# A change to a kernel

A Trainium2 kernel in raw Bass. Each change is traced through the code before it is run; then its result is given, and at the end why.

## The inputs

From the reference program:

~~~python
D_MODEL = 1024
BATCH = 1
SEQ = 1024
DEPTH = 1
DEC_BATCH = 8
DEC_SEQ = 16
PAST_LEN = 128
CHUNK = 64
MIX_WIDTH = D_MODEL
RMS_EPS = 1e-6
R_HEAD_DIM = 64
R_WIDTH = MIX_WIDTH // 2
R_HEADS = R_WIDTH // R_HEAD_DIM
R_DECAY_LORA = 64
R_AAA_LORA = 64
R_GATE_LORA = 160
P_RWKV = 3 * R_WIDTH + R_DECAY_LORA + R_AAA_LORA + R_GATE_LORA
R_SPLITS = (R_WIDTH, 2 * R_WIDTH, 3 * R_WIDTH, 3 * R_WIDTH + R_DECAY_LORA,
            3 * R_WIDTH + R_DECAY_LORA + R_AAA_LORA)
LN_X_EPS = 64e-5
L2_EPS = 1e-12
A_HEAD_DIM = 64
A_WIDTH = MIX_WIDTH - R_WIDTH
A_HEADS = A_WIDTH // A_HEAD_DIM
A_KV_HEADS = 2
A_GROUP = A_HEADS // A_KV_HEADS
A_KV_WIDTH = A_KV_HEADS * A_HEAD_DIM
A_SCALE = A_HEAD_DIM ** -0.5
WINDOW = 128
W_CHUNKS = WINDOW // CHUNK
BAND = (W_CHUNKS + 1) * CHUNK
P_TOTAL = P_RWKV + A_WIDTH + 2 * A_KV_WIDTH
PEER_HEADS = 8
PEER_QDIM = 256
PEER_HALF = PEER_QDIM // 2
N_KEYS = 128
N_EXPERTS = N_KEYS * N_KEYS
PEER_TOPK = 16
PEER_BLOCK = 256
~~~

The reference program's inputs, by name, type and shape:

~~~text
x_prompt: float32 [1, 1024, 1024]
x_sample: float32 [8, 16, 1024]
state_rwkv_shift: float32 [1, 8, 1, 1824]
state_rwkv_wkv: float32 [1, 8, 8, 64, 64]
cache_swa_k: float32 [1, 8, 128, 2, 64]
cache_swa_v: float32 [1, 8, 128, 2, 64]
norm_mix_g: float32 [1, 1024]
w_in: float32 [1, 1024, 2592]
rwkv_mu: float32 [1, 1824]
rwkv_w0: float32 [1, 512]
rwkv_w2: float32 [1, 64, 512]
rwkv_a0: float32 [1, 512]
rwkv_a2: float32 [1, 64, 512]
rwkv_g2: float32 [1, 160, 512]
rwkv_k_k: float32 [1, 512]
rwkv_k_a: float32 [1, 512]
rwkv_r_k: float32 [1, 8, 64]
rwkv_ln_w: float32 [1, 512]
rwkv_ln_b: float32 [1, 512]
attn_sinks: float32 [1, 8]
attn_out_g: float32 [1, 512]
w_out: float32 [1, 1024, 1024]
norm_ffn_g: float32 [1, 1024]
peer_w_q: float32 [1, 1024, 2048]
peer_key1: float32 [1, 128, 128]
peer_key2: float32 [1, 128, 128]
peer_down: float32 [1, 16384, 1024]
peer_up: float32 [1, 16384, 1024]
norm_final_g: float32 [1024]
~~~

## The kernel

This version passes the check below. Parts that the changes do not touch are left out, as marked.

~~~python
import math
from contextlib import ExitStack
import numpy as np
import concourse.bass as bass
from concourse import mybir
F32 = mybir.dt.float32
U32 = mybir.dt.uint32
ALU = mybir.AluOpType
ACT = mybir.ActivationFunctionType
AX = mybir.AxisListType
P = 128
D = 1024
SEQ = 1024
SAMPLES, STEPS = 8, 16
TOKENS = SEQ + SAMPLES * STEPS
TILES = TOKENS // P
PROMPT_TILES = SEQ // P
HEADS, HD = 8, 64
RW = HEADS * HD
LORA = 64
GLORA = 160
P_RWKV = 3 * RW + 2 * LORA + GLORA
Q0, K0, V0 = P_RWKV, P_RWKV + RW, P_RWKV + RW + 128
P_TOTAL = V0 + 128
KC = D // P
PAIRS = HEADS // 2
RMS_EPS = 1e-6
LN_EPS = 64e-5
L2_EPS = 1e-12
SCALE = HD ** -0.5
PGROUPS = 6
SPLIT_GROUP = 3
PG = P_TOTAL // PGROUPS
EXPERTS = 128 * 128
TOPK = 16
SLOTS = 8 * TOPK
MASK2, MASKN, IND, RC_COLS = 0, 256, 384, 392
TRI_X, TRI_I, TRI_S = MASK2, MASK2 + P, MASKN
DECAY = -math.exp(-0.5)
RKC, LNW, LNB, SINK = 0, RW, 2 * RW, 3 * RW
BC_COLS = 3 * RW + HEADS
NEG = -1e30
W0_ROW, A0_ROW, KK_ROW = 32, 64, 96
DVE_LINKS = 53
DVE_LINKS_SAMPLE = 62
ROUTE_LINKS = 37
END_LINKS = 4
class Signal:
    def __init__(self, ctx, nc, name, per=1, first=None):
        self.sem, self.per, self.first = ctx.enter_context(nc.semaphore(name)), per, first or per
    def due(self, t, k):
        return k if isinstance(t, int) and t == 0 else t * self.per + (self.first - self.per + k)
    def of(self, t):
        return self.first if isinstance(t, int) and t == 0 else self.per
class Link:
    def __init__(self, eng, ended, t):
        self.eng, self.ended, self.t, self.n = eng, ended, t, 0
    def __call__(self, ins):
        self.n += 1
        ins.then_inc(self.ended.sem, 1)
        self.eng.wait_ge(self.ended.sem, self.ended.due(self.t, self.n))
    def hold(self, ins, passed):
        self.n += 1
        ins.then_inc(self.ended.sem, 1)
        self.eng.wait_ge(self.ended.sem, self.ended.due(self.t, self.n)).then_inc(passed.sem, 1)
    def close(self):
        assert self.n == self.ended.of(self.t), (self.ended.sem, self.n, self.ended.of(self.t))
def row(vec):
    return vec.rearrange("(a n) -> a n", a=1)
def prepare(nc, A, C, W, spare, p_sample, ps):
    with ExitStack() as ctx:
        def sb(name, shape, dt=F32):
            return ctx.enter_context(nc.sbuf_tensor("pj_" + name, shape, dt))
        def signal(name, per=1):
            return Signal(ctx, nc, name, per)
# ... lines 76 to 108 left out
        def evacuations(g, odd):
            if g >= PGROUPS or g % 2 != odd:
                return []
            n = max(0, min(PG, P_RWKV - g * PG))
            return ([(p_sample[:, g * PG:g * PG + n], 0, g, n)] if n else []) + (
                [(pbuf[:, g * PG + n - P_RWKV:(g + 1) * PG - P_RWKV], n, g, PG - n)] if n < PG else [])
# ... lines 115 to 117 left out
            def load(j):
                if j >= 3:
                    sp.wait_ge(squared.sem, j - 2)
                    sp.wait_ge(transposed.sem, j - 2)
                sp.dma_start(x[:, j % 3, :], A["x"][x_row(j):x_row(j) + P, :]).then_inc(x_loaded[j % 3].sem, 16)
# ... lines 123 to 145 left out
        def _(pool):
            for n, z in enumerate(constant_zeros(C)):
                pool.memset(z, 0.0).then_inc(later_zeroed.sem, 1)
                pool.wait_ge(later_zeroed.sem, n + 1)
        @block.scalar
        def _(act):
            for j in range(TILES):
# ... lines 153 to 162 left out
                if j >= 2:
                    for out, at, g, n in evacuations(j - 2, 0):
                        act.wait_ge(proj_done.sem, max(g + 1, SPLIT_GROUP))
                        ins = act.activation(out, psP[:, g, at:at + n], ACT.Copy, scale=rstd[:, 0:1])
                    if evacuations(j - 2, 0):
                        ins.then_inc(act_evac.sem, 1)
        @block.vector
        def _(dve):
            dve.memset(zeros[:, :], 0.0).then_inc(zeroed.sem, 1)
            dve.wait_ge(const_loaded.sem, 32)
            for j in range(TILES):
# ... lines 174 to 185 left out
                if j >= 2:
                    for out, at, g, n in evacuations(j - 2, 1):
                        dve.wait_ge(proj_done.sem, max(g + 1, SPLIT_GROUP))
                        ins = dve.tensor_scalar(out, psP[:, g, at:at + n], rstd[:, 0:1], None, ALU.mult)
                    if evacuations(j - 2, 1):
# ... lines 191 to 194 left out
            def transposes(j):
                pe.wait_ge(x_loaded[j % 3].sem, 16 * (j // 3 + 1))
                if j:
                    pe.wait_ge(hT_ready.sem, 2 * j)
                for k in range(KC):
                    last = pe.transpose(psT[:, k, :], x[:, j % 3, k * P:(k + 1) * P], ident[:, :])
                last.then_inc(transposed.sem, 1)
            transposes(0)
            transposes(1)
            for g in range(PGROUPS):
                pe.wait_ge(w_in_loaded[g].sem, 16 * len(parts[g]))
                for k in range(KC):
                    last = pe.matmul(psP[:, g, 0:PG], hT_s[:, k, :], w_of(g, k), start=k == 0, stop=k == KC - 1)
                last.then_inc(proj_done.sem, 1)
                transposes(g + 2)
            transposes(TILES - 1)
CAND = [(0, 1, 0, 4), (1, 1, 0, 2), (2, 2, 0, 1),
        (0, 1, 4, 4), (1, 1, 2, 2), (2, 2, 1, 1), (4, 4, 0, 1),
        (0, 1, 8, 8), (1, 1, 4, 4), (2, 1, 2, 3), (3, 1, 2, 2), (4, 1, 1, 2), (5, 3, 1, 1), (8, 8, 0, 1)]
NCAND = sum(n * m for _, n, _, m in CAND)
RING = 12
DIAGS = 8
VECTOR_CREDIT = 8
WRING = 6
MARKS = 71
BEGIN, LAST, END = 6, 7, MARKS + 4
STAGES = ((6, 2, 0.2), (7, 4, 0.2),
          (16, 19, 0.7),
          (25, 14, 0.6),
          (28, 8, 0.3),
          (38, 21, 0.4),
          (42, 5, 0.7),
          (48, 14, 0.8),
          (59, 13, 0.0),
          (67, 13, 0.0),
          (71, 4, 0.2),
          (MARKS + 1, 1, 0.2), (MARKS + 2, 0, 0.2), (MARKS + 3, 5, 0.2), (END, 5, 0.2))
ADD_LAG, PE_LAG = 1, 2
FIRST = ((3, 3, 0.2), (5, 6, 0.2), (7, 6, 0.2), (16, 19, 0.7), (25, 14, 0.6), (28, 8, 0.3), (38, 21, 0.4), (42, 5, 0.7),
         (48, 12, 0.8), (59, 13, 0.0), (67, 10, 0.0), (71, 3, 0.2),
         (MARKS + 1, 1, 0.2), (MARKS + 2, 0, 0.2), (MARKS + 3, 3, 0.2), (END, 4, 0.2))
def stage_tables(stages, begin):
    upto, share, first, done = [0] * begin, {}, begin, 0
    for last, slots, on_vector in stages:
        for m in range(first, last + 1):
            upto.append(round(done + slots * (m - first + 1) / (last - first + 1)))
            share[m] = on_vector
        first, done = last + 1, done + slots
    assert done == SLOTS
    vector, owed = [], 0.0
    for s in range(SLOTS):
        mark = min(next(m for m, n in enumerate(upto) if n > s) + ADD_LAG, END)
        owed += share[mark]
        if owed >= 1.0:
            vector.append(s)
            owed -= 1.0
    return upto, vector, [s for s in range(SLOTS) if s not in vector]
TABLES = (stage_tables(FIRST, 1), stage_tables(STAGES, BEGIN))
slots_upto, on_vector, on_pe = ((lambda t, n=n: TABLES[min(t, 1)][n]) for n in range(3))
class Experts:
    def __init__(self, t, *work, last):
        self.table, self.work, self.last, self.mark, self.done = slots_upto(t), work, last, 0, [0] * len(work)
    def upto(self, mark, table=None):
        table = table or self.table
        while self.mark < mark:
            self.mark += 1
            for n, (run, lag) in enumerate(self.work):
                end = table[max(0, min(self.mark - lag, len(table) - 1))]
                if end > self.done[n]:
                    run(range(self.done[n], end))
                    self.done[n] = end
    def finish(self):
        self.upto(END + PE_LAG)
        assert all(n == SLOTS for n in self.done)
        self.last()
    def alone(self):
        table = [0] * BEGIN + list(range(1, SLOTS + 1))
        self.upto(len(table) - 1 + PE_LAG, table)
        self.last()
class Turn:
    def __init__(self, ahead, experts):
        self.ahead, self.experts, self.mark = ahead, experts, 0
    def upto(self, mark):
        while self.mark < mark:
            self.mark += 1
            if self.ahead and self.mark < BEGIN:
                self.ahead.upto(MARKS + self.mark)
            if self.ahead and self.mark == BEGIN:
                self.ahead.upto(END + PE_LAG)
            if self.ahead and self.mark == LAST:
                self.ahead.finish()
            self.experts.upto(self.mark)
PROJECTIONS = PROMPT_TILES * PGROUPS
SPLITS = PROMPT_TILES * -(-P_RWKV // PG)
PROJECTION_STAGES = ((1, 3), (2, 1), (4, 0), (7, 3), (16, 6), (25, 6), (28, 3), (38, 9), (48, 4), (60, 8), (MARKS, 5))
def projection_table():
    upto, first, done = [0], 1, 0
    for last, parts in PROJECTION_STAGES:
        upto += [round(done + parts * (m - first + 1) / (last - first + 1)) for m in range(first, last + 1)]
        first, done = last + 1, done + parts
    assert done == PROJECTIONS
    return upto
PROJECTIONS_UPTO = projection_table()
PROJECTION_ALONE = [19 <= next(m for m, n in enumerate(PROJECTIONS_UPTO) if n > i) <= 28 for i in range(PROJECTIONS)]
PROJECTION_BANK = [7 if PROJECTION_ALONE[i] else 6 + i % 2 for i in range(PROJECTIONS)]
assert any(PROJECTION_ALONE)
class Projections:
    def __init__(self, run, lag):
        self.run, self.lag, self.done = run, lag, 0
    def upto(self, mark):
        end = max(self.done, PROJECTIONS_UPTO[max(min(mark, 1), mark - self.lag)])
        self.run(range(self.done, end))
        self.done = end
    def finish(self):
        self.upto(MARKS + self.lag)
class Alone:
    def upto(self, mark):
        pass
def constants(nc, ctx):
    sb = lambda name, shape: ctx.enter_context(nc.sbuf_tensor("cn_" + name, shape, F32))
    return {
# ... lines 316 to 321 left out
        "g2b": sb("g2b", [P, RW]),
        "keysT": sb("keysT", [P, 2, P]),
        "iota": sb("iota", [P, NCAND]),
        "out_g": sb("out_g", [P, RW // P]), "norm_ffn": sb("norm_ffn", [P, D]),
    }
def constant_loads(A, C):
    loads = [(C["ident2"][:, :], A["ident2"]), (C["rc"][:, :], A["rc"][1]),
# ... lines 329 to 331 left out
             (C["g2b"][KK_ROW:KK_ROW + 1, :], row(A["k_k"])),
             (C["keysT"][:, 0, :], A["key1T"]), (C["keysT"][:, 1, :], A["key2T"]),
             (C["iota"][:, :], row(A["iota"]).to_broadcast([P, NCAND])), (C["out_g"][:, :], A["out_g_col"]),
             (C["norm_ffn"][:, :], row(A["norm_ffn"]).to_broadcast([P, D]))]
# ... lines 336 to 339 left out
def constant_zeros(C):
    return (C["w2a2"][0:LORA, RW:], C["w2a2"][LORA:P, 0:RW])
def mix_and_route(nc, A, C):
    with ExitStack() as ctx:
        def sb(name, shape, dt=F32):
            return ctx.enter_context(nc.sbuf_tensor("mx_" + name, shape, dt))
        def flag(name, per=1, first=None):
            return Signal(ctx, nc, name, per, first)
        ident, ident2, rc, bc, w2a2, g2a, g2b, keysT, iota = (C[n] for n in (
            "ident", "ident2", "rc", "bc", "w2a2", "g2a", "g2b", "keysT", "iota"))
        p_cur = sb("p_cur", [P, HEADS * P + RW])
        xs = sb("xs", [P, P_RWKV])
# ... lines 352 to 356 left out
        bonus = sb("bonus", [P, HEADS])
        fac = sb("fac", [P, 4, RW])
        bk = sb("bk", [P, 2, RW])
        arT = sb("arT", [P, PAIRS, 2 * P])
# ... lines 361 to 364 left out
        S = sb("S", [P, PAIRS, HD])
        ast = sb("ast", [P, 8, HEADS])
        best = sb("best", [P, 8, TOPK])
        gates = sb("gate", [P, 2, 8, TOPK])
        expert = sb("expert", [P, 2, SLOTS], U32)
        acc = sb("acc", [P, 4, D])
        stat = sb("stat", [P, 4])
        def part(buf, at, shape):
            names = "abcd"[:len(buf.shape) - 1]
            flat = buf[tuple([slice(None)] * len(buf.shape))]
            if len(buf.shape) > 2:
                flat = flat.rearrange(f"p {' '.join(names)} -> p ({' '.join(names)})")
            n = math.prod(shape)
            flat = flat[:, at:at + n]
            if len(shape) == 2:
                flat = flat.rearrange("p (a b) -> p a b", b=shape[1])
            if len(shape) == 3:
                flat = flat.rearrange("p (a b c) -> p a b c", b=shape[1], c=shape[2])
            return flat
        bT, kT = bkT[:, 0, :, :], bkT[:, 1, :, :]
        x2_of, tn_of = (lambda t: acc[:, 2 * (t % 2), :]), (lambda t: acc[:, 2 * (t % 2) + 1, :])
        pw, pwT = part(ex, 0, (2, HEADS, P)), part(fac, 0, (2, HEADS, P))
        X = part(p_cur, 0, (HEADS, P))
        rpT = part(p_cur, HEADS * P, (PAIRS, P))
        mu, p_kept, p_sample = part(ex, 0, (P_RWKV,)), part(ex, 0, (P_RWKV,)), part(fac, 0, (P_RWKV,))
        q_rows = sa[:, 1, :]
        kac = part(arT, 0, (RW,))
        cat = part(sa, 0, (D,))
        kk, k2, work2, work = (part(pqb, n * RW, (RW,)) for n in range(4))
        G, H = (part(pqk, n * D, (4, PAIRS, HD)) for n in range(2))
        qT = part(pqb, 2 * RW, (PAIRS, P))
        out_g = C["out_g"]
        lora = part(fac, 0, (2 * LORA + GLORA,))
        big = part(pqb, 0, (16, P))
        gain = C["norm_ffn"][:, :]
        s12 = part(pqk, 0, (16, P))
        aT = part(arT, 0, (KC, P))
        wring = [part(buf, at, (D,)) for buf, at in ((ex, 0), (ex, D), (fac, 0), (fac, D), (p_cur, 0), (xs, 0))]
        candb, cidx = part(pqk, 0, (8, NCAND)), part(pqk, 8 * NCAND, (8, NCAND))
        v16, i16f, f16 = (part(fac, n * 256, (16, TOPK)) for n in range(3))
        i16 = i16f.bitcast(U32)
        pos, posf, expf = (part(fac, 768 + n * 128, (8, TOPK)) for n in range(3))
        pos = pos.bitcast(U32)
        gsum = part(fac, 1160, (2, 8))
        cand = part(fac, 1280, (8, NCAND))
        ps = ctx.enter_context(nc.psum_tensor("mx_ps", [P, 8, 512], F32))
        bank = lambda n: ps[:, n, :]
        banks = lambda n, m: ps[:, n:n + m, :].rearrange("p b n -> p (b n)")
        ones = lambda at: loraT[at:at + 1, 2 * P:3 * P]
        v_of = lambda h: xs[:, 2 * RW + h * HD:2 * RW + (h + 1) * HD]
        GB = (0, 1, 4, 5)
        consts = flag("mix_consts")
        copied = flag("copied")
        ones_ready = flag("ones_ready")
        late_consts = flag("late_consts")
        tile_end = flag("mix_tile_end", 3, 4)
        p_in = flag("p_in", 16)
        prev_in = flag("prev_in", 16)
        prev_fix = flag("prev_fix")
        prev_rest = flag("prev_rest")
        vec_in = flag("vec_in", 16, 16 * 2)
        q_in = flag("q_in", 16)
        kv_in = flag("kv_in", 16)
        kv_in2 = flag("kv_in2")
        mask_in = flag("mask_in", 16)
        xs_ready = flag("xs_ready")
        lora_in = flag("lora_in")
# ... lines 432 to 496 left out
        q_out = flag("q_out", 4)
        q_ready = flag("q_ready", 4)
        sco_out = flag("sco_out", 4)
        sco_ready = flag("sco_ready", 4)
        smax_in = flag("smax_in")
        sexp = flag("sexp")
        route_link = flag("route_dve_link", ROUTE_LINKS)
        passed = flag("dve_passed")
        handed = flag("handed")
        row_in = [flag(f"row_in{r}", 16) for r in range(RING)]
# ... lines 507 to 521 left out
        def rows_sync(sp, src):
            sp.dma_start(xs[:, :], A["p_moved"][bass.ds(src, P), :]).then_inc(prev_in.sem, 16)
            sp.dma_start(p_kept, A["p_kept"][bass.ds(src, P), :]).then_inc(p_in.sem, 16)
            sp.dma_start(kac, row(A["k_a"]).to_broadcast([P, RW])).then_inc(vec_in.sem, 16)
# ... lines 526 to 551 left out
        def queries_sync(sp, t, m, src):
            sp.wait_ge(factors.sem, factors.due(t, 5))
            sp.dma_start(q_rows, proj[bass.ds(P + src, P), Q0:K0]).then_inc(q_in.sem, 16)
            if not m["sample"]:
                sp.wait_ge(n_out.sem, n_out.due(t, 1))
                sp.dma_start(m["kv"], proj[bass.ds(src, 2 * P), K0:P_TOTAL]
                             .rearrange("(n p) c -> p n c", p=P)).then_inc(kv_in.sem, 16)
                sp.dma_start(m["amask"], A["mask_prompt"][bass.ds(src, P), :]).then_inc(mask_in.sem, 16)
        def mix_scalar(act, t, m, slots):
# ... lines 561 to 590 left out
            for o in range(2):
                act.activation(X[:, 4 * o:4 * o + 4, 0:HD],
                               fac[:, 0, :].rearrange("p (q o c) -> p o q c", o=2, c=HD)[:, o], ACT.Copy)
            slots.upto(11)
            act.wait_ge(w0_out.sem, w0_out.due(t, 1))
# ... lines 596 to 638 left out
        def mix_vector(dve, t, m, slots):
            link = Link(dve, dve_link, t)
            sample, nk, width = m["sample"], m["nk"], m["width"]
            B = lambda c, n: bc[:, c:c + n]
# ... lines 643 to 679 left out
            dve.wait_ge(exps_ready.sem, exps_ready.due(t, 3))
            dve.tensor_tensor(fac[:, 1, :], r, ex[:, 0, :], ALU.mult).then_inc(factors.sem, 1)
            dve.tensor_tensor(fac[:, 2, :], work2, ex[:, 2, :], ALU.mult).then_inc(factors.sem, 1)
            dve.tensor_tensor(fac[:, 3, :], k2, ex[:, 2, :], ALU.mult).then_inc(factors.sem, 1)
            slots.upto(6)
            dve.wait_ge(exps_ready.sem, exps_ready.due(t, 4))
# ... lines 686 to 724 left out
            def decays(n):
                dve.wait_ge(exps_ready.sem, exps_ready.due(t, 5))
                first = m["column"](n)
                step = m["column"](n + 1) - first
                of = pc[:, :, first:first + 3 * step + 1:step].rearrange("p q n -> p n q").unsqueeze(3)
                link(dve.tensor_tensor(G[:, :, :, :], of.to_broadcast([P, 4, PAIRS, HD]),
                                       ident2[:, :].unsqueeze(1).unsqueeze(1).to_broadcast([P, 4, PAIRS, HD]), ALU.mult))
            def state_map(n):
                if n >= 4:
                    b = m["column"](n)
                    link(dve.tensor_tensor(G[:, n % 4, :, :], pc[:, :, b:b + 1].to_broadcast([P, PAIRS, HD]),
                                           ident2[:, :].unsqueeze(1).to_broadcast([P, PAIRS, HD]), ALU.mult))
                dve.wait_ge(gh_out.sem, gh_out.due(t, n + 1))
                dve.tensor_tensor(G[:, n % 4, :, :], G[:, n % 4, :, :], blocks(ps[:, GB[n % 4], 0:256], HD), ALU.add)\
                   .then_inc(g_ready.sem, 1)
            def next_state(n):
                dve.wait_ge(st_out.sem, st_out.due(t, n + 1))
                dve.wait_ge(h_ready.sem, h_ready.due(t, n + 1))
                dve.tensor_tensor(m["S"](m["column"](n)), blocks(ps[:, 2, 0:256], HD), H[:, n % 4, :, :],
                                  ALU.add)\
                   .then_inc(s_ready.sem, 1)
# ... lines 746 to 808 left out
        def key_gain(pe):
            pe.matmul(bank(4), ones(KK_ROW), g2b[KK_ROW:KK_ROW + 1, :], start=True, stop=True,
                      tile_position=(KK_ROW, 0)).then_inc(kkc_out.sem, 1)
        def mix_tensor(pe, t, m, slots):
# ... lines 813 to 841 left out
            for n in range(4):
                for q in range(PAIRS):
                    last = pe.transpose(ps[:, 2 + n, q * P:(q + 1) * P], fac[:, n, q * P:(q + 1) * P], ident[:, :])
                last.then_inc(facT_out.sem, 1)
            slots.upto(8)
            pe.wait_ge(facT_ready.sem, facT_ready.due(t, 4))
            def products(left, o, first, done):
                for q in range(PAIRS):
                    last = pe.matmul(ps[:, first + q // 2, (q % 2) * 256:(q % 2) * 256 + 256],
                                     left[half(o), q, :], arT[half(o), q, :], start=True, stop=True)
                last.then_inc(done.sem, 1)
            products(bT, 0, 0, pb_out)
# ... lines 854 to 860 left out
            for o in range(2):
                for q in range(PAIRS):
                    last = pe.matmul(ps[:, 2 + o, q * P:(q + 1) * P], arT[half(o), q, 0:P], bT[half(o), q, :],
                                     start=True, stop=True)
            last.then_inc(n_out.sem, 1)
            slots.upto(11)
            pe.wait_ge(pqk_ready.sem, pqk_ready.due(t, 2))
            for o in range(2):
                for q in range(PAIRS):
                    last = pe.matmul(ps[:, 4, (4 * o + q) * HD:(4 * o + q + 1) * HD], pqk[:, o, q, 0:P],
                                     v_of(2 * q + o), start=True, stop=True)
            last.then_inc(w0_out.sem, 1)
            pe.wait_ge(n_ready.sem, n_ready.due(t, 1))
            for i in range(m["applied"]):
# ... lines 875 to 881 left out
                if i < m["applied"] - 1:
                    for h in range(HEADS):
                        last = pe.matmul(ps[:, 2 + h // 4, (h % 4) * P:(h % 4 + 1) * P], pw[:, i % 2, h, :], powT(h),
                                         start=True, stop=True)
                    for h in range(HEADS if i < m["applied"] - 2 else 0):
                        last = pe.matmul(ps[:, 4 + h // 4, (h % 4) * P:(h % 4 + 1) * P], powT(h), pw[:, i % 2, h, :],
                                         start=True, stop=True)
                    last.then_inc(sq_out.sem, 1)
                for h in range(HEADS):
                    last = pe.matmul(ps[:, h // 4, (h % 4) * P:(h % 4 + 1) * P], powT(h), X[:, h, :],
                                     start=True, stop=True)
                last.then_inc(ap_out.sem, 1)
            slots.upto(17)
            pe.wait_ge(x_ready.sem, x_ready.due(t, m["applied"]))
            for o in range(2):
                for q in range(PAIRS):
                    last = pe.matmul(ps[half(o), 2, q * P:(q + 1) * P], X[:, 4 * o + q, 0:HD], pqb[:, o, q, P:2 * P],
                                     start=True, stop=True)
            last.then_inc(rp_out.sem, 1)
            for h in range(HEADS):
                o, q = h % 2, h // 2
                pe.matmul(ps[:, 3, h * HD:(h + 1) * HD], pqb[:, o, q, P:2 * P], X[:, 4 * o + q, HD:P],
                          start=True, stop=False)
                last = pe.matmul(ps[:, 3, h * HD:(h + 1) * HD], pqk[:, o, q, P:2 * P], v_of(h),
                                 start=False, stop=True)
            last.then_inc(y0_out.sem, 1)
            def transition(n):
# ... lines 909 to 911 left out
                for h in range(HEADS):
# ... lines 913 to 916 left out
                    tp = (32 * b, o * HD)
                    pe.matmul(ps[half(o), GB[b], q * HD:(q + 1) * HD], X[rows, 4 * o + q, 0:HD], beta,
                              start=True, stop=True, tile_position=tp)
                    pe.matmul(ps[half(o), GB[b], 256 + q * HD:256 + (q + 1) * HD], beta, X[rows, 4 * o + q, HD:P],
                              start=True, stop=False, tile_position=tp)
                    last = pe.matmul(ps[half(o), GB[b], 256 + q * HD:256 + (q + 1) * HD], kappa, value,
                                     start=False, stop=True, tile_position=tp)
                last.then_inc(gh_out.sem, 1)
            def state_product(n):
                for q in range(PAIRS):
                    for o in range(2):
                        last = pe.matmul(ps[half(o), 2, q * HD:(q + 1) * HD], G[half(o), n % 4, q, :],
                                         m["S"](m["column"](n))[half(o), q, :],
                                         start=True, stop=True, tile_position=(o * HD, o * HD))
                last.then_inc(st_out.sem, 1)
            for n in range(4):
# ... lines 933 to 936 left out
            for n in range(m["maps"]):
# ... lines 938 to 947 left out
                for q in range(PAIRS):
                    for o in range(2):
                        pe.matmul(ps[rows, m["y_banks"][o], q * HD:(q + 1) * HD], (m["rpT_odd"] if odd else rpT)[half(o), q, rows],
                                  m["S"](m["column"](n))[half(o), q, :], start=not sample or (q == 0 and not odd),
                                  stop=not sample or odd, skip_group_check=sample, tile_position=(o * HD, 32 * b))
                state_product(n)
# ... lines 954 to 961 left out
            if sample:
                pe.wait_ge(y_summed.sem, y_summed.due(t, 1))
            pe.matmul(bank(2), loraT[:, P:2 * P], g2a[:, :], start=True, stop=False)
            pe.matmul(bank(2), loraT[0:GLORA - P, 2 * P:3 * P], g2b[0:GLORA - P, :], start=False, stop=True)\
              .then_inc(gate_out.sem, 1)
            for j in range(4):
# ... lines 968 to 971 left out
            last.then_inc(qkT_out.sem, 1)
            def scores(h):
                g = h // 4
                if h >= 2:
                    pe.wait_ge(max_ready.sem, max_ready.due(t, h - 1))
                out = m["sc_bank"][h % 2]
                if sample:
                    for j in range(4):
                        pe.matmul(ps[32 * j:32 * j + 32, out, 0:2 * P], qT[half(g), h % 4, 32 * j:32 * j + 32],
                                  m["keyT"][half(g), 2 * j * P:(2 * j + 2) * P], start=True, stop=True,
                                  tile_position=(g * HD, 32 * j))
                    last = pe.matmul(ps[:, out, 2 * P:3 * P], qT[half(g), h % 4, :],
                                     m["keyT"][half(g), SAMPLES * P:], start=True, stop=True)
                else:
                    last = pe.matmul(ps[:, out, 0:width], qT[half(g), h % 4, :], m["keyT"][half(g), :],
                                     start=True, stop=True)
                last.then_inc(sc_out.sem, 1)
            pe.wait_ge(qkT_ready.sem, qkT_ready.due(t, 1))
            scores(0)
            pe.wait_ge(y_done.sem, y_done.due(t, 1))
            for h in range(HEADS):
                g, d = h // 4, h % 2
                if h + 1 < HEADS:
                    scores(h + 1)
                slots.upto(29 + h)
                pe.wait_ge(pr_ready.sem, pr_ready.due(t, h + 1))
# ... lines 998 to 1013 left out
                else:
                    for n in range(nk):
                        last = pe.matmul(ps[:, m["o_bank"], out], m["prT"][d][:, n * P:(n + 1) * P],
                                         m["kv"][:, n, values], start=n == 0, stop=n == nk - 1)
                last.then_inc(o_out.sem, 1)
        def w_block(n):
            return A["w_out"][n * P:(n + 1) * P, :] if n < KC else A["w_q"][n - KC]
        def route_sync(sp, t, xrow):
            sp.wait_ge(y_done.sem, y_done.due(t, 1))
            if t >= 2:
                sp.wait_ge(y_stored.sem, y_stored.due(t - 2, 16))
            sp.dma_start(x2_of(t), A["x"][bass.ds(xrow, P), :]).then_inc(x_in.sem, 16)
            for n in range(24):
                if n >= WRING:
                    sp.wait_ge(w_used.sem, w_used.due(t, n - WRING + 1))
                sp.dma_start(wring[n % WRING], w_block(n)).then_inc(w_loaded[n % WRING].sem, 16)
        def route_scalar(act, t, slots):
            blocks = lambda ap: ap.rearrange("p (a n) -> p a n", n=P)
            slots.upto(39)
            act.wait_ge(mT_out.sem, mT_out.due(t, 1))
            act.activation(aT[:, 0:4, :], blocks(bank(0)), ACT.Copy)
            for k in range(4):
                last = act.activation(aT[:, 4 + k, :], ps[:, 1, k * P:(k + 1) * P], ACT.Copy, scale=out_g[:, k:k + 1])
            last.then_inc(mT_ready.sem, 1)
            slots.upto(42)
            act.wait_ge(ssq_ready.sem, ssq_ready.due(t, 1))
            act.activation(stat[:, 1:2], stat[:, 1:2], ACT.Sqrt).then_inc(std_ready.sem, 1)
            slots.upto(43)
            act.wait_ge(tT_out.sem, tT_out.due(t, 1))
            act.activation(aT, blocks(banks(0, 2)), ACT.Copy).then_inc(tT_ready.sem, 1)
            for g in range(4):
                slots.upto(44 + g)
                act.wait_ge(q_out.sem, q_out.due(t, g + 1))
                act.activation(s12[:, 4 * g:4 * g + 4, :], blocks(bank(2 + g)), ACT.Copy).then_inc(q_ready.sem, 1)
            slots.upto(48)
            for g in range(4):
                act.wait_ge(sco_out.sem, sco_out.due(t, g + 1))
                act.activation(s12[:, 4 * g:4 * g + 4, :], blocks(bank(g)), ACT.Copy).then_inc(sco_ready.sem, 1)
            slots.upto(60)
            act.wait_ge(smax_in.sem, smax_in.due(t, 1))
            gate = gates[:, t % 2, :, :]
            act.activation(gate, gate, ACT.Exp).then_inc(sexp.sem, 1)
            act.wait_ge(sexp.sem, sexp.due(t, 1))
        def route_tensor(pe, t, slots):
            tn = tn_of(t)
            def weights(n):
                pe.wait_ge(w_loaded[n % WRING].sem, w_loaded[n % WRING].due(t, 16 * (n // WRING + 1)))
                return wring[n % WRING]
            slots.upto(39)
            pe.wait_ge(cat_ready.sem, cat_ready.due(t, 1))
            for k in range(KC):
                last = pe.transpose(ps[:, k // 4, (k % 4) * P:(k % 4 + 1) * P], cat[:, k * P:(k + 1) * P], ident[:, :])
            last.then_inc(mT_out.sem, 1)
            slots.upto(40)
            pe.wait_ge(mT_ready.sem, mT_ready.due(t, 1))
            for k in range(KC):
                if k == 4:
                    slots.upto(41)
                w = weights(k)
                for n in range(2):
                    last = pe.matmul(bank(2 + n), aT[:, k, :], w[:, n * 512:(n + 1) * 512],
                                     start=k == 0, stop=k == KC - 1)
                last.then_inc(w_used.sem, 1)
            pe.wait_ge(w_used.sem, w_used.due(t, KC))
            pe.sem_inc(wo_out.sem, 1)
            slots.upto(43)
            pe.wait_ge(tn_ready.sem, tn_ready.due(t, 1))
            for k in range(KC):
                last = pe.transpose(ps[:, k // 4, (k % 4) * P:(k % 4 + 1) * P], tn[:, k * P:(k + 1) * P], ident[:, :])
            last.then_inc(tT_out.sem, 1)
            slots.upto(44)
            pe.wait_ge(tT_ready.sem, tT_ready.due(t, 1))
            for g in range(4):
                slots.upto(44 + g)
                for j in range(4):
                    w = weights(KC + 4 * g + j).rearrange("p (k n) -> p k n", n=P)
                    for k in range(KC):
                        last = pe.matmul(ps[:, 2 + g, j * P:(j + 1) * P], w[:, k, :], aT[:, k, :],
                                         start=k == 0, stop=k == KC - 1)
                    last.then_inc(w_used.sem, 1)
                pe.wait_ge(w_used.sem, w_used.due(t, KC + 4 * g + 4))
                pe.sem_inc(q_out.sem, 1)
            slots.upto(48)
            for g in range(4):
                pe.wait_ge(q_ready.sem, q_ready.due(t, g + 1))
                for j in range(4):
                    last = pe.matmul(ps[:, g, j * P:(j + 1) * P], s12[:, 4 * g + j, :], keysT[:, j % 2, :],
                                     start=True, stop=True)
                last.then_inc(sco_out.sem, 1)
        def route_vector(dve, t, slots):
            link = Link(dve, route_link, t)
            x2, tn, gate = x2_of(t), tn_of(t), gates[:, t % 2, :, :]
            slots.upto(42)
            dve.wait_ge(x_in.sem, x_in.due(t, 16))
            dve.wait_ge(wo_out.sem, wo_out.due(t, 1))
            link(dve.tensor_tensor(x2[:, :], x2[:, :], banks(2, 2), ALU.add))
            link(dve.tensor_tensor_reduce(out=tn[:, :], in0=x2[:, :], in1=x2[:, :], scale=1.0, scalar=0.0,
                                          op0=ALU.mult, op1=ALU.add, accum_out=stat[:, 0:1]))
            dve.tensor_scalar(stat[:, 1:2], stat[:, 0:1], 1.0 / D, RMS_EPS, ALU.mult, ALU.add)\
               .then_inc(ssq_ready.sem, 1)
            dve.wait_ge(std_ready.sem, std_ready.due(t, 1))
            link(dve.reciprocal(stat[:, 1:2], stat[:, 1:2]))
            dve.scalar_tensor_tensor(out=tn[:, :], in0=x2[:, :], scalar=stat[:, 1:2], in1=gain,
                                     op0=ALU.mult, op1=ALU.mult).then_inc(tn_ready.sem, 1)
            slots.upto(49)
            dve.wait_ge(sco_ready.sem, sco_ready.due(t, 4)).then_inc(passed.sem, 1)
            for h in range(16):
                last = dve.max(v16[:, h, 0:8], s12[:, h, :])
            link.hold(last, passed)
            slots.upto(50)
            for h in range(16):
                dve.max_index(i16[:, h, 0:8], v16[:, h, 0:8], s12[:, h, :])
            slots.upto(51)
            for h in range(16):
                last = dve.match_replace(big[:, h, :], v16[:, h, 0:8], s12[:, h, :], NEG)
            link.hold(last, passed)
            slots.upto(52)
            for h in range(16):
                last = dve.max(v16[:, h, 8:16], big[:, h, :])
            link.hold(last, passed)
            slots.upto(53)
            for h in range(16):
                last = dve.max_index(i16[:, h, 8:16], v16[:, h, 8:16], big[:, h, :])
            link(last)
            slots.upto(54)
            link(dve.tensor_copy(f16, i16))
            halves = lambda x: x.rearrange("p (h s) k -> p h s k", s=2)
            v, f = halves(v16), halves(f16)
            link(dve.tensor_scalar(f[:, :, 0, :], f[:, :, 0, :], 128.0, None, ALU.mult))
            for dst, src in ((cand, v), (cidx, f)):
                at = 0
                slots.upto(55 if dst is cand else 56)
                for a, n, b, w in CAND:
                    out = dst[:, :, at:at + n * w]
                    if n == 1:
                        last = dve.tensor_tensor(out, src[:, :, 1, b:b + w],
                                                 src[:, :, 0, a:a + 1].to_broadcast([P, 8, w]), ALU.add)
                    else:
                        last = dve.tensor_tensor(out, src[:, :, 0, a:a + n],
                                                 src[:, :, 1, b:b + 1].to_broadcast([P, 8, n]), ALU.add)
                    at += n * w
            link.hold(last, passed)
            slots.upto(57)
            for h in range(8):
                last = dve.max(best[:, h, 0:8], cand[:, h, :])
            link.hold(last, passed)
            slots.upto(58)
            for h in range(8):
                dve.max_index(pos[:, h, 0:8], best[:, h, 0:8], cand[:, h, :])
            for h in range(8):
                last = dve.match_replace(candb[:, h, :], best[:, h, 0:8], cand[:, h, :], NEG)
            link.hold(last, passed)
            slots.upto(59)
            for h in range(8):
                last = dve.max(best[:, h, 8:16], candb[:, h, :])
            link.hold(last, passed)
            for h in range(8):
                last = dve.max_index(pos[:, h, 8:16], best[:, h, 8:16], candb[:, h, :])
            link(last)
            dve.tensor_tensor(gate[:, :, :], best[:, :, :], best[:, :, 0:1].to_broadcast([P, 8, TOPK]),
                              ALU.subtract).then_inc(smax_in.sem, 1)
            link(dve.tensor_copy(posf, pos))
            for mark, heads, ranks, n in ((60, (0, 8), (0, 4), 8), (61, (0, 8), (4, 8), 20), (62, (0, 2), (8, 16), NCAND),
                                          (63, (2, 4), (8, 16), NCAND), (65, (4, 6), (8, 16), NCAND),
                                          (66, (6, 8), (8, 16), NCAND)):
                slots.upto(mark)
                hs, rs = slice(*heads), slice(*ranks)
                shape = [P, heads[1] - heads[0], ranks[1] - ranks[0], n]
                at_rank = part(pqb, 0, tuple(shape[1:]))
                link(dve.tensor_tensor(at_rank, iota[:, 0:n].unsqueeze(1).unsqueeze(1).to_broadcast(shape),
                                       posf[:, hs, rs].unsqueeze(3).to_broadcast(shape), ALU.is_equal))
                link(dve.tensor_tensor(at_rank, at_rank, cidx[:, hs, 0:n].unsqueeze(2).to_broadcast(shape), ALU.mult))
                link(dve.tensor_reduce(expf[:, hs, rs], at_rank, AX.X, ALU.add))
            link.hold(dve.tensor_copy(expert[:, t % 2, :], expf.rearrange("p h k -> p (h k)")), handed)
            dve.wait_ge(sexp.sem, sexp.due(t, 1))
            link(dve.tensor_reduce(gsum[:, 0, :], gate[:, :, :], AX.X, ALU.add))
            link(dve.reciprocal(gsum[:, 1, :], gsum[:, 0, :]))
            link(dve.tensor_tensor(gate[:, :, :], gate[:, :, :],
                                   gsum[:, 1, :].unsqueeze(2).to_broadcast([P, 8, TOPK]), ALU.mult))
            link.close()
        none = Alone()
        with ExitStack() as own:
            W = {"hT": own.enter_context(nc.sbuf_tensor("pj_hT", [P, PROMPT_TILES, KC, P], F32)),
                 "w": own.enter_context(nc.sbuf_tensor("pj_w", [P, 2, KC, PG], F32)),
                 "rstd": own.enter_context(nc.sbuf_tensor("pj_rstd", [P, TILES], F32))}
            prepare(nc, A, C, W, [[(0, 4, part(ex, 0, (4, PG))), (4, 4, part(fac, 0, (4, PG)))],
                                  [(0, 4, part(pqb, 0, (4, PG))), (4, 4, part(pqk, 0, (4, PG)))],
                                  [(0, 4, part(xs, 0, (4, PG))), (4, 4, part(acc, 0, (4, PG)))],
                                  [(2 * n, 2, part(buf, 0, (2, PG))) for n, buf in enumerate((sa, arT, bk, bkT))]], p_sample, ps)
            def sb1(name, shape):
                return own.enter_context(nc.sbuf_tensor("st_" + name, shape, F32))
            NK = SAMPLES + 1
# ... lines 1206 to 1208 left out
            m = {
                "sample": True, "nk": NK, "width": 3 * P, "maps": SAMPLES, "applied": 4,
                "column": lambda n: 2 * (n % 4) + n // 4,
                "kv": sb1("kv", [P, NK, 256]), "amask": sb1("amask", [P, 3 * P])[:, :], "keyT": keyT_s[:, :],
# ... lines 1213 to 1224 left out
            def projections_tensor(pe):
                def products(parts):
                    for i in parts:
                        g, u = divmod(i, PROMPT_TILES)
                        if g >= 2:
                            pe.wait_ge(w_next[g % 2].sem, 16 * (g // 2))
                        busy = max((j for j in range(i) if PROJECTION_BANK[j] == PROJECTION_BANK[i]), default=-1)
                        if i and PROJECTION_BANK[i - 1] != PROJECTION_BANK[i] and PROJECTION_ALONE[i]:
                            busy = i - 1
# ... lines 1234 to 1306 left out
            def _(act):
                slots = projections_scalar(act)
                mix_scalar(act, 0, m, slots)
                route_scalar(act, 0, slots)
                slots.finish()
                for n in range(3):
                    act.wait_ge(proj_stored[n].sem, 16 * len(range(n, PROJECTIONS, 3)))
            @block.vector
            def _(dve):
                dve.memset(loraT[32:64, 2 * P:], 1.0)
                dve.memset(loraT[64:P, 2 * P:], 1.0).then_inc(ones_ready.sem, 1)
                mix_vector(dve, 0, m, none)
                route_vector(dve, 0, none)
            @block.tensor
            def _(pe):
                pe.wait_ge(ones_ready.sem, 1)
                slots = projections_tensor(pe)
                mix_tensor(pe, 0, m, slots)
                route_tensor(pe, 0, slots)
                slots.finish()
        with ExitStack() as own:
            def sb2(name, shape, dt=F32):
                return own.enter_context(nc.sbuf_tensor("ex_" + name, shape, dt))
# ... lines 1330 to 1342 left out
            def load_gain(sp, t):
                sp.wait_ge(tile_end.sem, tile_end.due(t, 0))
                sp.dma_start(gain_f, row(A["norm_final"]).to_broadcast([P, D])).then_inc(gain_f_in.sem, 16)
            def store_y(sp, t):
                sp.wait_ge(y_ready.sem, y_ready.due(t, 1))
                sp.dma_start(A["y"][bass.ds(t * P, P), :], x2_of(t)).then_inc(y_stored.sem, 16)
            def experts_gpsimd(pool, t):
                pool.wait_ge(handed.sem, handed.due(t, 1)).then_inc(row_free.sem, 1)
                for s in range(SLOTS):
                    g = t * SLOTS + s
                    if g >= RING:
                        u, old = divmod(g - RING, SLOTS)
                        used, on, credit = \
                            (dve_used, on_vector(u), VECTOR_CREDIT) if old in on_vector(u) else (pe_used, on_pe(u), DIAGS)
                        pool.wait_ge(used.sem, used.due(u, on.index(old) + 1 + credit)).then_inc(row_free.sem, 1)
                    pool.indirect_dma_start(rows[:, g % RING, :], None, A["experts"],
                                            bass.IndirectOffsetOnAxis(expert[:, t % 2, s:s + 1], 0))\
                        .then_inc(row_in[g % RING].sem, 16)
# ... lines 1361 to 1377 left out
                def last():
                    act.wait_ge(ssq2_ready.sem, ssq2_ready.due(t, 1))
                    act.activation(stat[:, 3:4], stat[:, 3:4], ACT.Sqrt).then_inc(std2_ready.sem, 1)
# ... lines 1381 to 1398 left out
                def dots(slots):
                    for s in slots:
                        g = t * SLOTS + s
                        r = g % RING
                        dve.wait_ge(row_in[r].sem, 16 * (g // RING + 1))
                        dve.tensor_tensor_reduce(out=down[:, r, :], in0=down[:, r, :], in1=tn[:, :],
                                                 scale=1.0, scalar=0.0, op0=ALU.mult, op1=ALU.add,
                                                 accum_out=coef[:, s:s + 1]).then_inc(dotted.sem, 1)
                def add(slots):
                    for s in slots:
                        if s in on_vector(t):
                            n, r = on_vector(t).index(s), (t * SLOTS + s) % RING
                            dve.wait_ge(coefs.sem, coefs.due(t, s + 1))
                            dve.wait_ge(dve_used.sem, dve_used.due(t, n + VECTOR_CREDIT))
                            dve.scalar_tensor_tensor(out=x2[:, :], in0=up[:, r, :], scalar=coef[:, s:s + 1],
                                                     in1=x2[:, :], op0=ALU.mult, op1=ALU.add)\
                               .then_inc(dve_used.sem, 1)
# ... lines 1416 to 1433 left out
            T = PROMPT_TILES
# ... lines 1435 to 1461 left out
            def _(pool):
                for t in range(T + 1):
                    experts_gpsimd(pool, t)
# ... lines 1465 to 1496 left out
            def _(pe):
# ... lines 1498 to 1501 left out
                for t in range(T):
# ... lines 1503 to 1505 left out
                    route_tensor(pe, t + 1, slots)
                    pe.wait_ge(sco_out.sem, sco_out.due(t + 1, 4))
                    pe.sem_inc(tile_end.sem, 1)
                    if t + 1 < T:
# ... lines 1510 to 1514 left out
def build(nc, A):
    A["proj"] = nc.dram_tensor("proj_rows", (P + TOKENS, P_TOTAL), F32, kind="Internal").ap()
    A["p_moved"] = nc.dram_tensor("moved_rows", (1 + SEQ, P_RWKV), F32, kind="Internal").ap()
    A["p_kept"] = nc.dram_tensor("kept_rows", (SEQ, P_RWKV), F32, kind="Internal").ap()
    with ExitStack() as ctx:
        C = constants(nc, ctx)
        mix_and_route(nc, A, C)
# ... lines 1522 to 1547 left out
OUTPUTS = {
# ... lines 1549 to 1552 left out
def kernel(**inputs):
# ... lines 1554 to 1579 left out
    A = {name: nc.dram_tensor(name, x.shape, F32, kind="ExternalInput").ap() for name, x in arrays.items()}
    A.update({name: nc.dram_tensor(name, shape, F32, kind="ExternalOutput").ap() for name, shape in OUTPUTS.items()})
# ... lines 1582 to 1591 left out
~~~

## The check

Each version is built for the chip and then run in the instruction-level simulator with its race detector on. The run must end, and the outputs must be finite and agree with the reference within bounds. A version can fail by a data race, a semaphore race, a deadlock, NaN or inf, wrong values, a read of memory that it has not written, or a refusal by the build. The simulator fills memory that was never written with NaN and refuses most reads of bytes that still belong to an earlier tile.

## Change 1, to the kernel above

~~~diff
--- before.py
+++ after.py
@@ -43,7 +43,7 @@
 W0_ROW, A0_ROW, KK_ROW = 32, 64, 96
 DVE_LINKS = 53
 DVE_LINKS_SAMPLE = 62
-ROUTE_LINKS = 37
+ROUTE_LINKS = 41
 END_LINKS = 4
 class Signal:
     def __init__(self, ctx, nc, name, per=1, first=None):
@@ -223,15 +223,16 @@
           (25, 14, 0.6),
           (28, 8, 0.3),
           (38, 21, 0.4),
-          (42, 5, 0.7),
-          (48, 14, 0.8),
-          (59, 13, 0.0),
-          (67, 13, 0.0),
-          (71, 4, 0.2),
-          (MARKS + 1, 1, 0.2), (MARKS + 2, 0, 0.2), (MARKS + 3, 5, 0.2), (END, 5, 0.2))
+          (42, 9, 0.7),
+          (47, 16, 0.8),
+          (51, 4, 0.3),
+          (59, 8, 0.0),
+          (67, 11, 0.0),
+          (71, 3, 0.2),
+          (MARKS + 1, 1, 0.2), (MARKS + 2, 0, 0.2), (MARKS + 3, 4, 0.2), (END, 4, 0.2))
 ADD_LAG, PE_LAG = 1, 2
-FIRST = ((3, 3, 0.2), (5, 6, 0.2), (7, 6, 0.2), (16, 19, 0.7), (25, 14, 0.6), (28, 8, 0.3), (38, 21, 0.4), (42, 5, 0.7),
-         (48, 12, 0.8), (59, 13, 0.0), (67, 10, 0.0), (71, 3, 0.2),
+FIRST = ((3, 3, 0.2), (5, 6, 0.2), (7, 6, 0.2), (16, 18, 0.7), (25, 14, 0.6), (28, 8, 0.3), (38, 20, 0.4), (42, 7, 0.7),
+         (47, 13, 0.8), (51, 4, 0.3), (59, 8, 0.0), (67, 10, 0.0), (71, 3, 0.2),
          (MARKS + 1, 1, 0.2), (MARKS + 2, 0, 0.2), (MARKS + 3, 3, 0.2), (END, 4, 0.2))
 def stage_tables(stages, begin):
     upto, share, first, done = [0] * begin, {}, begin, 0
@@ -1038,17 +1039,21 @@
             slots.upto(42)
             act.wait_ge(ssq_ready.sem, ssq_ready.due(t, 1))
             act.activation(stat[:, 1:2], stat[:, 1:2], ACT.Sqrt).then_inc(std_ready.sem, 1)
-            slots.upto(43)
             act.wait_ge(tT_out.sem, tT_out.due(t, 1))
             act.activation(aT, blocks(banks(0, 2)), ACT.Copy).then_inc(tT_ready.sem, 1)
-            for g in range(4):
-                slots.upto(44 + g)
+            slots.upto(44)
+            def queries(g):
                 act.wait_ge(q_out.sem, q_out.due(t, g + 1))
                 act.activation(s12[:, 4 * g:4 * g + 4, :], blocks(bank(2 + g)), ACT.Copy).then_inc(q_ready.sem, 1)
-            slots.upto(48)
-            for g in range(4):
+            def scores(g):
                 act.wait_ge(sco_out.sem, sco_out.due(t, g + 1))
                 act.activation(s12[:, 4 * g:4 * g + 4, :], blocks(bank(g)), ACT.Copy).then_inc(sco_ready.sem, 1)
+            for g in range(4):
+                slots.upto(45 + g)
+                queries(g)
+                if g:
+                    scores(g - 1)
+            scores(3)
             slots.upto(60)
             act.wait_ge(smax_in.sem, smax_in.due(t, 1))
             gate = gates[:, t % 2, :, :]
@@ -1083,6 +1088,12 @@
             last.then_inc(tT_out.sem, 1)
             slots.upto(44)
             pe.wait_ge(tT_ready.sem, tT_ready.due(t, 1))
+            def scores(g):
+                pe.wait_ge(q_ready.sem, q_ready.due(t, g + 1))
+                for j in range(4):
+                    last = pe.matmul(ps[:, g, j * P:(j + 1) * P], s12[:, 4 * g + j, :], keysT[:, j % 2, :],
+                                     start=True, stop=True)
+                last.then_inc(sco_out.sem, 1)
             for g in range(4):
                 slots.upto(44 + g)
                 for j in range(4):
@@ -1093,13 +1104,10 @@
                     last.then_inc(w_used.sem, 1)
                 pe.wait_ge(w_used.sem, w_used.due(t, KC + 4 * g + 4))
                 pe.sem_inc(q_out.sem, 1)
+                if g:
+                    scores(g - 1)
             slots.upto(48)
-            for g in range(4):
-                pe.wait_ge(q_ready.sem, q_ready.due(t, g + 1))
-                for j in range(4):
-                    last = pe.matmul(ps[:, g, j * P:(j + 1) * P], s12[:, 4 * g + j, :], keysT[:, j % 2, :],
-                                     start=True, stop=True)
-                last.then_inc(sco_out.sem, 1)
+            scores(3)
         def route_vector(dve, t, slots):
             link = Link(dve, route_link, t)
             x2, tn, gate = x2_of(t), tn_of(t), gates[:, t % 2, :, :]
@@ -1115,26 +1123,27 @@
             link(dve.reciprocal(stat[:, 1:2], stat[:, 1:2]))
             dve.scalar_tensor_tensor(out=tn[:, :], in0=x2[:, :], scalar=stat[:, 1:2], in1=gain,
                                      op0=ALU.mult, op1=ALU.mult).then_inc(tn_ready.sem, 1)
-            slots.upto(49)
-            dve.wait_ge(sco_ready.sem, sco_ready.due(t, 4)).then_inc(passed.sem, 1)
-            for h in range(16):
-                last = dve.max(v16[:, h, 0:8], s12[:, h, :])
-            link.hold(last, passed)
-            slots.upto(50)
-            for h in range(16):
-                dve.max_index(i16[:, h, 0:8], v16[:, h, 0:8], s12[:, h, :])
-            slots.upto(51)
-            for h in range(16):
-                last = dve.match_replace(big[:, h, :], v16[:, h, 0:8], s12[:, h, :], NEG)
-            link.hold(last, passed)
-            slots.upto(52)
-            for h in range(16):
-                last = dve.max(v16[:, h, 8:16], big[:, h, :])
-            link.hold(last, passed)
-            slots.upto(53)
-            for h in range(16):
-                last = dve.max_index(i16[:, h, 8:16], v16[:, h, 8:16], big[:, h, :])
-            link(last)
+            for half in range(2):
+                heads = range(8 * half, 8 * half + 8)
+                slots.upto(47 + 4 * half)
+                dve.wait_ge(sco_ready.sem, sco_ready.due(t, 2 * half + 2)).then_inc(passed.sem, 1)
+                for h in heads:
+                    last = dve.max(v16[:, h, 0:8], s12[:, h, :])
+                link.hold(last, passed)
+                slots.upto(48 + 4 * half)
+                for h in heads:
+                    dve.max_index(i16[:, h, 0:8], v16[:, h, 0:8], s12[:, h, :])
+                for h in heads:
+                    last = dve.match_replace(big[:, h, :], v16[:, h, 0:8], s12[:, h, :], NEG)
+                link.hold(last, passed)
+                slots.upto(49 + 4 * half)
+                for h in heads:
+                    last = dve.max(v16[:, h, 8:16], big[:, h, :])
+                link.hold(last, passed)
+                slots.upto(50 + 4 * half)
+                for h in heads:
+                    last = dve.max_index(i16[:, h, 8:16], v16[:, h, 8:16], big[:, h, :])
+                link(last)
             slots.upto(54)
             link(dve.tensor_copy(f16, i16))
             halves = lambda x: x.rearrange("p (h s) k -> p h s k", s=2)
~~~

### Trace

1. Hunks in diff order.
- `ROUTE_LINKS` goes 37 → 41, the increments of `route_dve_link` per tile.
- `STAGES` and `FIRST` get new slot counts and vector shares.
- `route_scalar`: `slots.upto(43)` is removed. Four query copies (banks 2..5 to `s12`) and four score copies (banks 0..3 to `s12`) are interleaved. Signals: `q_out`, `q_ready`, `sco_out`, `sco_ready`.
- `route_tensor`: `scores(g - 1)` is issued after the query product of group g, with `scores(3)` last.
- `route_vector`: top-16 selection over `s12` runs in two halves of 8 heads, gated on `sco_ready` 2 and then 4. It touches `v16`, `i16`, `big`, `route_dve_link` and `dve_passed`.

2. Do the tables still sum to `SLOTS` = 128? `STAGES` running totals: 2, 6, 25, 39, 47, 68, 77, 93, 97, 105, 116, 119, 120, 120, 124, 128. `FIRST`: 3, 9, 15, 33, 47, 55, 75, 82, 95, 99, 107, 117, 120, 121, 121, 124, 128. Both satisfy `assert done == SLOTS`.

3. Does `link.close()` hold? The replaced block had `hold` after the first max, after the replace and after the second max, plus one `link(last)`: 4. Each half now makes the same 4, so 8. The growth is 4, and 37 + 4 = 41.

4. Can the PE and ScalarE orders deadlock against each other? PE: products 0 (`q_out` 1), products 1 (`q_out` 2), `scores(0)` on `q_ready` 1, products 2 (`q_out` 3), `scores(1)` on `q_ready` 2, products 3 (`q_out` 4), `scores(2)` on 3, `scores(3)` on 4. ScalarE: `queries(0)`, `queries(1)`, `scores(0)` on `sco_out` 1, `queries(2)`, `scores(1)` on `sco_out` 2, `queries(3)`, `scores(2)`, `scores(3)`. Each wait is on something the other engine has issued earlier. No cycle appears.

5. Are PSUM banks shared unsafely? Products use banks 2, 3, 4, 5 and scores use 0, 1, 2, 3. Banks 0 and 1 held the transposes; ScalarE copied them before `tT_ready`, which PE awaits. `scores(2)` rewrites bank 2 after `q_ready` 3, beyond the bank 2 copy at `q_ready` 1. `scores(3)` rewrites bank 3 after `q_ready` 4. While ScalarE reads bank 0 or 1, PE can be writing bank 5, a different bank. The Trainium skill's PSUM page makes bank × quadrant the unit of collision, so these are apart.

6. Is `s12` safe? ScalarE overwrites rows 4g..4g+3 with scores only after `sco_out` g + 1, carried by the last matmul reading them. VectorE half 0 reads rows 0..7 after `sco_ready` 2, while later copies write rows 8..15. Half 1 waits for `sco_ready` 4. These rows are ordered.

7. Where do the VectorE results land, and who else owns those bytes this early? `v16, i16f, f16 = (part(fac, n * 256, (16, TOPK)) for n in range(3))`: `v16` is `fac` columns 0..255 and `i16` is 256..511. `big` is in `pqb`. The weight ring is `wring = [... (ex, 0), (ex, D), (fac, 0), (fac, D), (p_cur, 0), (xs, 0)]`, so `wring[2]` is `fac` columns 0..1023, containing both `v16` and `i16`.

8. Which weight blocks occupy `wring[2]`? Block n uses `wring[n % WRING]` with `WRING = 6`, so blocks 2, 8, 14 and 20. The query products of group g read blocks `KC + 4 * g + j`. Group 0 reads 8..11, group 1 reads 12..15, group 2 reads 16..19 and group 3 reads 20..23. Block 20 is therefore read by PE at g = 3, j = 0, from `fac` columns 0..1023.

9. Does `sco_ready` 2 imply that block 20 has been consumed? Backwards: `sco_ready` 2 comes from ScalarE `scores(1)`, in loop trip g = 2, after `sco_out` 2. PE raises `sco_out` 2 at its own trip g = 2, after `w_used` KC + 12 = 20, covering blocks 0..19 only. Products of group 3 are issued after that `scores(1)`. ScalarE waits on `q_out` 4 only in trip g = 3, after it has incremented `sco_ready` to 2. So nothing in that chain covers block 20.

10. Could the other VectorE waits add the missing edge? At t = 0 the stream is `route_vector(dve, 0, none)`, and `Alone.upto` does nothing. Between `tn_ready` and the first max stands only `dve.wait_ge(sco_ready.sem, sco_ready.due(t, 2 * half + 2))`, which for half 0 is 2. The increment of `passed` is no wait. Hence `dve.max(v16[:, h, 0:8], s12[:, h, :])` for h = 0..7 writes `fac` columns 0..119 in 8-wide pieces, with nothing ordering it against PE.

11. Is the DMA side ordered? `route_sync` loads block 20 after `w_used` 15, and completion is signalled on `w_loaded[2]`, awaited only by PE. VectorE has no wait on it, so the write of `v16` is also unordered against that DMA. Either the DMA lands over the maxima or VectorE overwrites weights that PE is about to read. The replaced code waited for `sco_ready` 4, which needs `sco_out` 4, after all 24 `w_used` increments; that edge is lost for half 0.

12. Does half 0 stay narrow enough in practice? It goes on to write `i16` rows 0..7 (`fac` 256 upward) and `v16[:, h, 8:16]`, all inside block 20's 1024 columns. On the PE side group 3 has 32 matmuls, and the first 8 read block 20 after `scores(1)`; ScalarE needs one bank copy before VectorE starts. Timing may separate the accesses, but no semaphore does.

13. Can the new slot marks hang? VectorE reaches mark 47 before `sco_ready` 2. For `STAGES` slot 92 needs ring slot 80 freed, due on PE at about mark 46, ahead of its group 2 products. PE waits for no VectorE mark above that. The lines of `experts_tensor` and `experts_scalar` are left out, so this rests on the tables; no cycle shows.

14. Weighing. Counts, tables, banks and the PE/ScalarE interleave close. The unordered overlap of `v16`/`i16` with `wring[2]`, block 20, exists at t = 0 and in every later tile, against both a PE read and a DMA write. A race detector should report it before corrupted query weights or maxima show as wrong values. The forecast is a data race in SBUF on `fac`.

Verdict before the run: it fails with a data race (chance of passing: 4 in 100).

### Result

The version failed with a data race.

~~~text
RaceCondition: Single-core race (core 0)
WRITE(mx_fac) without proper synchronization with prior op READ(mx_fac) which is PE instruction #1191, but this WRITE is only synchronized with PE instructions through #1182.
Prior Instruction I-3009 :  PE Matmult wait:S[w_loaded2]>=64 out=[dt.float32@mx_ps_set+2560:[[4096, 128], [1, 128]]] in=[dt.float32@mx_arT_set:[[1024, 128], [1, 128]], dt.float32@mx_fac_set:[[2048, 128], [1, 128]]] start_tensor_calc=True stop_tensor_calc=False tile_size=(128, 128) tile_position=(0, 0) 
Current Instruction I-1556 : DVE Max out=[dt.float32@mx_fac_set:[[2048, 128], [1, 8]]] in=[dt.float32@mx_pqk_set:[[2048, 128], [1, 128]]] 
~~~

## Trying a fix

Steps 7 to 11 found this fault: VectorE's `Max` writes `v16` in `mx_fac`, while PE #1191, waiting on `w_loaded2` at 64, reads block 20 from `wring[2]`. `sco_ready` 2 orders the write only after PE #1182. Blocks 18 and 19 are already finished there, so their ring slots should be the ones in `fac`.

~~~diff
--- before.py
+++ after.py
@@ -401,5 +401,5 @@
         s12 = part(pqk, 0, (16, P))
         aT = part(arT, 0, (KC, P))
-        wring = [part(buf, at, (D,)) for buf, at in ((ex, 0), (ex, D), (fac, 0), (fac, D), (p_cur, 0), (xs, 0))]
+        wring = [part(buf, at, (D,)) for buf, at in ((fac, 0), (fac, D), (ex, 0), (ex, D), (p_cur, 0), (xs, 0))]
         candb, cidx = part(pqk, 0, (8, NCAND)), part(pqk, 8 * NCAND, (8, NCAND))
         v16, i16f, f16 = (part(fac, n * 256, (16, TOPK)) for n in range(3))
~~~

`fac` now carries blocks 18 and 19 last, both covered by `w_used` 20 before `sco_out` 2, so the maxima and indices of half 0 meet no live weights. Blocks 20 and 21 move to `ex`. All six first loads share the `y_done` wait, and `rows_sync` refills `xs`, the home of block 23, before `p_kept` in `ex`. Counts and space do not change. The risk is a left-out early writer of `ex`, or a hidden second fault. Chance of passing: 82 in 100.

The patched version passed the check.

The run confirms that the reordered ring closes the reported race and that no second fault shows in the check; the patched version was not run on a chip. The patch cures the fault: it adds no wait and keeps the early half 0 and the whole change. Where `rows_sync` is called is left out, so the safety of `ex` against the next tile's `p_kept` rests partly on the passing run.

## Why change 1 failed

Bytes that two engines share need a semaphore edge from the last reader to the next writer. The rule is in the code's use of `wring`, and the message confirms it. Before the change, the wait for `sco_ready` 4 came after all 24 `w_used` increments and so protected `fac`.

The Trainium skill's architecture overview says engines run in parallel, ordered only by semaphores, so a chip could multiply overwritten weights (not run).

The trace in hindsight. The forecast of the trace was right. Steps 8 to 10 decided it, and they hold. One detail of step 13 is false: by `stage_tables` and `STAGES`, slot 80 falls in `on_vector`, so its ring row is freed by `dve_used`, with its add due on VectorE at mark 45, and not by PE at about mark 46; the step's conclusion of no hang is not changed by it. The result settles the doubt of step 12: timing does not count, since the checker found no semaphore edge. The unordered DMA of step 11 follows from the code but is not named in the message. The patched version orders it too: the last weights loaded into `fac` are blocks 18 and 19, and PE awaits those loads before the products that `w_used` 20 counts. Step 13 rested partly on left-out expert lines; the patched version keeps the same tables and completes, which supports it.

To carry over. When a consumer is started on a partial count of a semaphore, list every buffer it touches and check whether the dropped full count was also what ordered those bytes behind the last conflicting accesses of another engine or a DMA, here the reads and loads of a weight ring sharing `fac`.
